# A change to a kernel

A Trainium2 kernel in raw Bass. Each change is traced through the code before it is run; then its result is given, and at the end why.

## The inputs

From the reference program:

~~~python
D_MODEL = 1024
BATCH = 1
SEQ = 256
DEPTH = 1
GRID_W = 64
CTX_LEN = 256
EPS = 1e-6
ROPE_THETA = 10000.0
Q_BLOCK = 128
DIFF_HEADS = 4
DIFF_HEAD_DIM = 64
DIFF_V_DIM = 2 * DIFF_HEAD_DIM
DIFF_WIDTH = DIFF_HEADS * DIFF_V_DIM
DIFF_SCALE = DIFF_HEAD_DIM ** -0.5
MLA_HEADS = 4
MLA_NOPE = 128
MLA_ROPE = 64
MLA_V = 128
MLA_Q_RANK = 256
MLA_KV_RANK = 128
MLA_WIDTH = MLA_HEADS * MLA_V
MLA_SCALE = (MLA_NOPE + MLA_ROPE) ** -0.5
MIX_WIDTH = DIFF_WIDTH + MLA_WIDTH
ROPE_PAIRS = DIFF_HEAD_DIM // 4
IN_SPLITS = (DIFF_HEADS * 2 * DIFF_HEAD_DIM,
             DIFF_HEADS * 2 * DIFF_HEAD_DIM,
             DIFF_HEADS * DIFF_V_DIM,
             MLA_Q_RANK,
             MLA_KV_RANK,
             MLA_ROPE)
IN_COLS = sum(IN_SPLITS)
N_EXPERTS = 32
TOP_K = 4
D_FF = 1024
SWIGLU_LIMIT = 7.0
SWIGLU_ALPHA = 1.702
MOE_BLOCK = 128
PLE_DIM = 256
MIX_WIDTH_2 = D_MODEL
POOL_WIDTH = MIX_WIDTH_2 // 2
POOL_WINDOWS = (2, 4, 8, 16)
N_POOL_GROUPS = len(POOL_WINDOWS)
def setup_inputs(seed=0):
    out = dict(first_inputs(seed))
    for name, value in second_inputs(seed + 1).items():
        if name != "x":
            out[name + "_2"] = value
    return out
def setup_inputs(seed=0):
    import zlib
    import numpy as np
    out = dict(_drawn_inputs(seed))
    spreads = {}
    factors = {'attn_norm_w': 3.856,
     'q_norm_w': 8.0,
     'kv_norm_w': 8.0,
     'lambda_q1': 4.064,
     'lambda_q2': 64.0,
     'lambda_k2': 3.886,
     'subln_w': 12.773,
     'router_b': 26.702,
     'b1': 28.535,
     'b2': 35.641,
     'attn_sinks_2': 5.295,
     'ln1_b_2': 2.892,
     'ln2_b_2': 3.158,
     'b_ple_gate_2': 8.0,
     'ffn_norm_w': 4.26}
    for name, (base, spread) in spreads.items():
        noise = np.random.default_rng([zlib.crc32(name.encode()), seed]).standard_normal(out[name].shape)
        drawn = base * np.exp(spread * noise) if base else spread * noise
        out[name] = __import__('jax').numpy.asarray(drawn.astype(out[name].dtype))
    for name, factor in factors.items():
        out[name] = (out[name] * factor).astype(out[name].dtype)
    return out
~~~

## The kernel

This version passes the check below. Parts that the changes do not touch are left out, as marked.

~~~python
from contextlib import ExitStack
import concourse.bass as bass
from concourse import mybir
F32 = mybir.dt.float32
F32R = mybir.dt.float32r
I32 = mybir.dt.int32
U32 = mybir.dt.uint32
ALU = mybir.AluOpType
ACT = mybir.ActivationFunctionType
AX = mybir.AxisListType.X
P = 128
D = 1024
KD = D // P
T = 256
NT = T // P
EPS = 1e-6
H = 4
DQ, DK, DV, CQ, CKV, KR = 0, 512, 1024, 1536, 1792, 1920
IN_COLS = 1984
Q_RANK, KV_RANK, NOPE, ROPE = 256, 128, 128, 64
DIFF_SCALE = 64 ** -0.5
MLA_SCALE = (NOPE + ROPE) ** -0.5
LAM_INIT = 0.8 - 0.6
KEYS = 2 * T
E = 32
TOP_K = 4
FF = 1024
CAP = 64
ROUNDS = T // CAP
LIMIT = 7.0
ALPHA = 1.702
IN2 = 1280
LN_EPS = 1e-5
DEEPNORM = 2.0 ** 0.25
FF2 = 4096
QH, KVH, HD = 8, 2, 64
SLOPES = [2.0 ** (-8.0 * (h + 1) / QH) for h in range(QH)]
SLOTS = 12
SLOT = 2048
ADA0 = [("ada0", k) for k in range(KD)]
W_IN = [("w_in", k) for k in range(KD)]
MLA = [("w_uq", 0), ("w_ukv", 0)]
ADA12 = [(f"ada{t}", k) for t in (1, 2) for k in range(KD)]
W_OUT = [("w_out", j) for j in range(4)]
FRONT = ADA0 + W_IN + MLA + ADA12 + W_OUT
PAIRS = E // 2
PAIR_BLOCKS = [("w1", k, i) for k in range(4) for i in range(2)] + [("w2", j, i) for j in range(2) for i in range(2)]
PAIR_CHUNKS = 2 * len(PAIR_BLOCKS)
N_FRONT = len(FRONT)
N_MOE = PAIRS * PAIR_CHUNKS
assert PAIR_CHUNKS == 2 * SLOTS
BACK = ([("w_in2", k) for k in range(KD)] + [("w_out2", j) for j in range(4)]
        + [("w_ple", 0)] + [("ff1", 0)] + [c for j in range(13) for c in (("ff1", j + 1), ("ff2", j))]
        + [("ff1", 14), ("gate", 0), ("ff2", 13), ("ff1", 15), ("gate", 1), ("ff2", 14), ("ff2", 15), ("gate", 2), ("gate", 3)])
CHUNK = {c: n for n, c in enumerate(FRONT)}
CHUNK.update({c: N_FRONT + N_MOE + n for n, c in enumerate(BACK)})
ROUNDED = 4
BACK_SLOTS = SLOTS - ROUNDED
QKV = (512, IN2)
POOLED = (0, 512)
SPLIT = [c for c in BACK if c[0] != "w_ple"]
SPLIT[KD:KD] = [("w_in2u", k) for k in range(KD)]
IN_RING_HI = [c for c in SPLIT if c[0] not in ("gate", "w_in2u")]
SPLIT_IN_BLOCK = [[c for c in (("ff1", j + 2), ("ff2", j + 1)) if c in SPLIT] for j in range(16)]
SPLIT_IN_BLOCK[12:] = [[("ff1", 14), ("gate", 0), ("ff2", 13)], [("ff1", 15), ("gate", 1), ("ff2", 14)],
                       [("ff2", 15), ("gate", 2)], [("gate", 3)]]
HELD = 3
AHEAD = 3
SPLIT_BY_POOL = list(range(AHEAD)) + [SPLIT.index(("w_out2", 0)), SPLIT.index(("w_out2", 2))]
SPLIT_BY_DVE = [n for n in range(len(SPLIT)) if n not in SPLIT_BY_POOL]
FIRST_OUT2 = SPLIT.index(("w_out2", 0))
FIRST_FF = FIRST_OUT2 + 4
N_BEFORE = N_FRONT + N_MOE
FREED_BY_PAIR = [(n % SLOTS, n) for n in range(N_BEFORE - SLOTS, N_BEFORE) if n % SLOTS < BACK_SLOTS]
SLOT_OF, USE_OF, AFTER = {}, {}, {}
# ... lines 76 to 83 left out
SPLIT_FROM = 2
HALVES = [(0, SLOT // 2), (SLOT // 2, IN_COLS)]
N_PROJ = CHUNK[("w_in", KD - 1)] + 1
# ... lines 87 to 89 left out
FRONT_TILES = (
# ... lines 91 to 96 left out
UNITS = [("d", h, t) for h in range(H) for t in range(NT)] + [("m", h, t) for h in range(H) for t in range(NT)]
PRODUCTS_IN_STEP = {4: [0], 5: [1], 6: [2], 7: [3], 8: [4], 9: [5, 6], 10: [7]}
# ... lines 99 to 112 left out
def skewed_order(n_units):
    order = []
    for i in range(n_units + 3):
        for what, u in (("score", i), ("mix", i - 1), ("turn", i - 2), ("value", i - 3)):
            if 0 <= u < n_units:
                order.append((what, u))
    return order
# ... lines 120 to 129 left out
ROUTER_TILES = ["x1T0_0", "x1T0_1", "router_row", "router_shift", "parts0", "logits0", "x1T1_0", "x1T1_1", "logits1", "rank"]
FRONT_TILES += ROUTER_TILES
UNITS2 = [(h, b) for h in range(QH // 2) for b in reversed(range(NT))]
BACK_TILES = [f"xT{t}_{j}" for t in range(NT) for j in range(2)] + [f"in{t}_{n}" for t in range(NT) for n in (1, 2)]
BACK_TILES += ["in0_0", "in1_0", "kT", "qT0", "qT1"]
SECOND_TILES = []
# ... lines 136 to 139 left out
SECOND_BANKS = (5, 2, 3, 4, 0, 1)
HEAD_OF_WIDE = {"h1T0_0": 6, "h1T0_1": 7, "ple0_0": 1, "ple0_1": 2, "ple1_0": 5, "ple1_1": 0, "h1T1_0": 3, "h1T1_1": 4}
GATE_TILES = {"gate0_0": 0, "gate0_1": 1, "gate1_0": 2, "gate1_1": 6, "gate1_2": 7}
GATES = [(0, 0, 512), (0, 512, 1024), (1, 0, 512), (1, 512, 768), (1, 768, 1024)]
def place_tiles():
    held, at = [0] * 8, {}
    def put(name, bank):
        at[name] = (bank, held[bank])
        held[bank] += 1
    for part in (FRONT_TILES, BACK_TILES):
# ... lines 150 to 166 left out
GATE_BANKS, UP_BANKS, GATHER_BANKS, OUT_BANKS = (0, 1), (2, 3), (4, 5), (6, 7)
TURN_BANKS, SHARE_BANK, MIX_BANKS = GATE_BANKS, UP_BANKS[0], GATHER_BANKS
def build(nc, a, out):
    with ExitStack() as ctx:
        address = {}
        def sb(name, shape, dt=F32):
            t = ctx.enter_context(nc.sbuf_tensor(name, shape, dt))
            size = 4
            for n in shape[1:]:
                size *= n
            address[name] = nc.sbuf_base - size
            return t
        def over(name, shape, place, skip=0):
            return nc.alloc_sbuf_tensor_at(name, shape, F32, offset=address[place] + 4 * skip)
        sems, count = {}, {}
        def sem(name):
            if name not in sems:
                sems[name] = ctx.enter_context(nc.semaphore(name))
                count[name] = 0
            return sems[name]
        banks = [ctx.enter_context(nc.psum_tensor(f"bank{i}", [P, 512], F32)) for i in range(8)]
        ring = sb("ring", [P, SLOTS, SLOT])
# ... lines 189 to 261 left out
        ahead = lamv[0:2 * E, 0:2, :].rearrange("p a c -> p (a c)")
        evens = lamv[0:2 * E, 2, 0:PAIRS]
        out2 = o[:, 0, :]
        gs = mrows[:, 1:3, :].rearrange("p a n -> p (a n)")
# ... lines 266 to 268 left out
        actT = dq[:].rearrange("p a (j s) -> p (a j) s", j=4)
# ... lines 270 to 327 left out
        def full(name):
            return sem(f"bank_full{tile_at[name][0]}")
        def drained(name):
            return sem(f"bank_drained{tile_at[name][0]}")
        def use(name):
            return tile_at[name][1]
        def bank(name):
            return banks[tile_at[name][0]]
        def claim(pe, name):
            if use(name):
                pe.wait_ge(drained(name), use(name))
            return bank(name)
        def take(eng, name):
            eng.wait_ge(full(name), use(name) + 1)
            return bank(name)
        def wait_read(eng, name):
            eng.wait_ge(drained(name), use(name) + 1)
        def stepper(eng, link):
            def step(ins, name=None, tile=None, wait=True):
                if tile is not None:
                    s, v = drained(tile), use(tile) + 1
                else:
                    s = sem(name or link)
                    count[name or link] += 1
                    v = count[name or link]
                ins.then_inc(s, 1)
                if wait:
                    eng.wait_ge(s, v)
            return step
        def ring_wait(eng, chunk):
            eng.wait_ge(sem(f"landed{SLOT_OF[chunk]}"), 16 * USE_OF[chunk])
        def slot(chunk):
            return ring[:, SLOT_OF[chunk], :]
        def used_wait(eng, chunk):
# ... lines 362 to 374 left out
            else:
                eng.wait_ge(sem("ring_freed"), CHUNK[chunk] + 1)
        def in_hi(k, lo, hi):
            if k == 0:
                return in_hi_d[:, lo:hi] if hi <= SLOT // 2 else in_hi_e[:, lo - SLOT // 2:hi - SLOT // 2]
            if k == 1:
                return in_hi_c[:, lo:hi]
            n = k - SPLIT_FROM
            return in_hi_a[:, n, lo:hi] if n < SLOTS - KD else in_hi_b[:, n - (SLOTS - KD), lo:hi]
        def splits_at(j):
            return [SPLIT.index(c) for c in SPLIT_IN_BLOCK[j]]
        def hi_of(n):
            gate_homes = [gate_hi_a[:, 0, :], gate_hi_a[:, 1, :], gate_hi_b[:], gate_hi_c[:]]
            kind, j = SPLIT[n]
            if kind == "w_in2":
                return qkv_hi[:, j, :]
            if kind == "w_in2u":
                return w_lo[:, SLOT_OF["w_in2", j], IN2:IN2 + POOLED[1]]
            return gate_homes[j] if kind == "gate" else w_hi[:, IN_RING_HI.index(SPLIT[n]) % ROUNDED, :]
        def of_ring(n):
            kind, j = SPLIT[n]
            cols = {"w_in2": QKV, "w_in2u": POOLED}.get(kind, (0, SLOT))
            return ("w_in2", j) if kind == "w_in2u" else (kind, j), slice(*cols)
        def round_weights(act, n):
            chunk, cols = of_ring(n)
            if SPLIT[n] in IN_RING_HI[KD:]:
                used_wait(act, IN_RING_HI[IN_RING_HI.index(chunk) - ROUNDED])
            ring_wait(act, chunk)
            act.activation(hi_of(n).bitcast(F32R), slot(chunk)[:, cols], ACT.Copy).then_inc(sem("w_rounded"), 1)
        def rest_of_weights(eng, n):
            chunk, cols = of_ring(n)
            eng.wait_ge(sem("w_rounded"), n + 1)
            eng.tensor_tensor(w_lo[:, SLOT_OF[chunk], cols].bitcast(F32R), slot(chunk)[:, cols], hi_of(n), ALU.subtract)\
                .then_inc(sem("w_split_pool" if n in SPLIT_BY_POOL else "w_split"), 1)
        def split_weights(pe, part):
            n = SPLIT.index(part)
            if n in SPLIT_BY_POOL:
                pe.wait_ge(sem("w_split_pool"), SPLIT_BY_POOL.index(n) + 1)
            else:
                pe.wait_ge(sem("w_split"), SPLIT_BY_DVE.index(n) + 1)
            chunk, cols = of_ring(n)
            return (hi_of(n).bitcast(F32R), w_lo[:, SLOT_OF[chunk], cols].bitcast(F32R))
        def source(kind, k):
# ... lines 418 to 434 left out
            if kind == "w_out":
                return a["w_out"][0, k * 2 * P:(k + 1) * 2 * P, :].rearrange("(k p) n -> p k n", p=P), slice(0, SLOT), 2
        def load_chunk(sp, chunk):
            src, cols, parts = source(*chunk)
            dst = slot(chunk)[:, cols]
            if parts:
                dst = dst.rearrange("p (k n) -> p k n", k=parts)
            b = CHUNK[chunk] - N_BEFORE
            if b >= BACK_SLOTS:
                used_wait(sp, BACK[b - BACK_SLOTS])
            elif AFTER[chunk] > 0:
                sp.wait_ge(sem("ring_freed"), AFTER[chunk])
            sp.dma_start(dst, src).then_inc(sem(f"landed{SLOT_OF[chunk]}"), 16)
        def max_no(u, c):
            return sum(2 if k == "d" else 1 for k, _, _ in UNITS[:u]) + c + 1
        MAIN, OVER = "", "over_"
        def moe(name, which):
            return sem(which + name)
        def mine(i):
            return slice(CAP * i, CAP * i + CAP)
        def freed_by(n, i, which):
            return n * PAIR_CHUNKS + ((N_FRONT if which == MAIN else SLOTS) + i + 1)
        def block_slot(i):
            return (N_FRONT + 2 * i) % SLOTS
        def by_twos(x, turned=False):
            if turned:
                return x.rearrange("p (k r s) -> p k r s", k=2, r=2)
            return x.rearrange("p (k s r) -> p k r s", k=2, r=2)
        def by_fours(x):
            return x.rearrange("p (s r) -> p r s", r=4)
        def load_most(eng):
            wait_read(eng, "rank")
            return eng.value_load(most_i[0:1, 0:1], min_val=0, max_val=T)
        def pair_loads(sp, n, pair, which):
            for i, (kind, k, second) in enumerate(PAIR_BLOCKS):
                expert = pair * 2 + second
                if kind == "w1":
                    src = a["w1"][0, expert, k * 2 * P:(k + 1) * 2 * P, :].rearrange("(p r) n -> p (r n)", p=P)
                else:
                    src = a["w2"][0, expert, k * 4 * P:(k + 1) * 4 * P, :].rearrange("(p r) n -> p (r n)", p=P)
                s = block_slot(i)
                sp.wait_ge(moe("ring_freed", which),
                           n * PAIR_CHUNKS + ((N_FRONT if which == MAIN else SLOTS) + 2 * i + 2 - SLOTS))
                sp.dma_start(ring[:, s:s + 2, :].rearrange("p a n -> p (a n)"), src)\
                    .then_inc(moe(f"block_landed{s // 2}", which), 16)
        def sp_overflow(sp):
            count_ = load_most(sp)
            with sp.If(count_ > CAP):
                sp.wait_ge(sem("ring_freed"), N_FRONT + N_MOE)
                for r in range(1, ROUNDS):
                    with sp.If(count_ > r * CAP):
                        with sp.Fori(0, PAIRS) as pair:
                            pair_loads(sp, pair + (r - 1) * PAIRS, pair, OVER)
                        sp.wait_ge(moe("ring_freed", OVER), SLOTS + r * N_MOE)
        def block_landed(pe, n, i, which):
            pe.wait_ge(moe(f"block_landed{block_slot(i) // 2}", which), (n * 2 + (2 * i // SLOTS + 1)) * 16)
        def rows_of(i, rows):
            s = block_slot(i)
            return ring[:, s:s + 2, :].rearrange("p a n -> p (a n)").rearrange("p (r n) -> p r n", r=rows)
        def gather(pe, n, which, y_read):
            pe.wait_ge(moe("sel_ready", which), n + 1)
            if y_read is not None:
                pe.wait_ge(moe("y_added", which), y_read)
            for k in range(KD):
                if y_read is None and k % 4 == 0:
                    pe.wait_ge(sem("hf_done"), 3 + k // 4)
                for t in range(NT):
                    m = pe.matmul(banks[GATHER_BANKS[k // 4]][:, k % 4 * P:(k % 4 + 1) * P], hf[:, t, k * P:(k + 1) * P],
                                  sel[:, t, :], start=t == 0, stop=t == 1, skip_group_check=True)
                if k % 4 == 3:
                    m.then_inc(moe("xt_full", which), 1)
        def hidden(pe, n, which):
            for k in range(KD):
                at = k // 2 * 2
                if k % 4 == 0:
                    pe.wait_ge(moe("xt_read", which), n * 2 + (k // 4 + 1))
                if k % 2 == 0:
                    for i in range(2):
                        block_landed(pe, n, at + i, which)
                for q, bank_no in enumerate(GATE_BANKS + UP_BANKS):
                    for i in range(2):
                        m = pe.matmul(banks[bank_no][mine(i), :], gathered[:, k, mine(i)],
                                      rows_of(at + i, 2)[:, k % 2, q * 512:(q + 1) * 512],
                                      start=k == 0, stop=k == KD - 1, skip_group_check=True)
                    if k == KD - 1 and q == 1:
                        m.then_inc(moe("gate_full", which), 1)
                if k % 2 == 1:
                    m.then_inc(moe("ring_freed", which), 4)
                if k == 5:
                    pe.wait_ge(sem("bias_split"), 2)
                    pe.wait_ge(moe("selg_ready", which), n + 1)
                    for q, bank_no in enumerate(GATE_BANKS + UP_BANKS):
                        m = pe.matmul(banks[bank_no][:], pick[:].bitcast(F32R),
                                      b1rows[:, q * 512:(q + 1) * 512].bitcast(F32R),
                                      start=False, stop=False, skip_group_check=True)
        def pe_rest(pe, n, which, ahead):
            for half in range(2):
                pe.wait_ge(moe("gated", which), n * 2 + (half + 1))
                for j in range(4):
                    m = pe.transpose(banks[TURN_BANKS[half]][:, j * P:(j + 1) * P],
                                     act_rows[:, half * 4 + j, :], ident[:])
                m.then_inc(moe("turned", which), 1)
                if half == 0:
                    pe.wait_ge(moe("selg_ready", which), n + 1)
                    for t in range(NT):
                        m = pe.transpose(banks[SHARE_BANK][:, t * P:(t + 1) * P], selg[:, t, :], ident[:])
                    m.then_inc(moe("share_full", which), 1)
            for j in range(2):
                pe.wait_ge(moe("act_read", which), n * 2 + (j + 1))
                for i in range(2):
                    block_landed(pe, n, 8 + 2 * j + i, which)
                for c in range(2):
                    for r in range(4):
                        for i in range(2):
                            k = 4 * j + r
                            m = pe.matmul(banks[OUT_BANKS[c]][mine(i), :], actT[:, k, mine(i)],
                                          rows_of(8 + 2 * j + i, 4)[:, r, c * 512:(c + 1) * 512],
                                          start=k == 0, stop=k == KD - 1, skip_group_check=True)
                    if j == 1 and c == 0:
                        m.then_inc(moe("out_half", which), 1)
                m.then_inc(moe("ring_freed", which), 4)
                if j == 0:
                    for c in range(2):
                        pe.matmul(banks[OUT_BANKS[c]][:], pick[:].bitcast(F32R),
                                  b2rows[:, c * 512:(c + 1) * 512].bitcast(F32R),
                                  start=False, stop=False, skip_group_check=True)
            pe.wait_ge(moe("share_read", which), n + 1)
            pe.wait_ge(moe("xt_read", which), n * 2 + (2 + 2 * ahead))
            for q in range(4):
                t, c = divmod(q, 2)
                if q < 2:
                    pe.wait_ge(moe("out_read", which), n * 2 + (c + 1))
                else:
                    pe.wait_ge(moe("y_added", which), n * 4 + q)
                pe.matmul(banks[MIX_BANKS[c]][:], selgT[:, t * P:(t + 1) * P], out2[:, c * 512:(c + 1) * 512],
                          start=True, stop=True, skip_group_check=True).then_inc(moe("mixed", which), 1)
        def gather_out(act, n, which):
            for j in range(2):
                act.wait_ge(moe("xt_full", which), n * 2 + (j + 1))
                act.activation(gathered[:, 4 * j:4 * j + 4, :],
                               banks[GATHER_BANKS[j]][:].rearrange("p (k s) -> p k s", k=4), ACT.Copy)\
                    .then_inc(moe("xt_read", which), 1)
        def sigmoids(act, n, which):
            for half in range(2):
                cols = slice(half * 512, half * 512 + 512)
                act.wait_ge(moe("gate_clipped", which), n * 2 + (half + 1))
                act.activation(sg[:, cols], gs[:, cols], ACT.Sigmoid, scale=ALPHA).then_inc(moe("sigmoid", which), 1)
        def act_rest(act, n, which):
            for half in range(2):
                act.wait_ge(moe("turned", which), n * 2 + (half + 1))
                act.activation(actT[:, 4 * half:4 * half + 4, :],
                               banks[TURN_BANKS[half]][:].rearrange("p (j s) -> p j s", j=4), ACT.Copy)\
                    .then_inc(moe("act_read", which), 1)
            act.wait_ge(moe("share_full", which), n + 1)
            act.activation(selgT, banks[SHARE_BANK][:, 0:T], ACT.Copy).then_inc(moe("share_read", which), 1)
        def select(dve, n, pair, which):
            for t in range(NT):
                for i in range(2):
                    m = dve.tensor_scalar(sel[:, t, mine(i)], iota_s, slots[:, t, bass.ds(pair * 2 + i, 1)], None,
                                          ALU.is_equal)
            m.then_inc(moe("sel_ready", which), 1)
        def dve_pair(dve, n, pair, which):
            for t in range(NT):
                for i in range(2):
                    m = dve.tensor_scalar(selg[:, t, mine(i)], iota_s, slots[:, t, bass.ds(pair * 2 + i, 1)],
                                          gates[:, t, bass.ds(pair * 2 + i, 1)], ALU.is_equal, ALU.mult)
            dve.tensor_scalar(pick[:].bitcast(F32R), ahead, evens[:, bass.ds(pair, 1)], None, ALU.is_equal)\
                .then_inc(moe("selg_ready", which), 1)
            dve.wait_ge(moe("gate_full", which), n + 1)
            for half in range(2):
                dve.tensor_scalar(gs[:, half * 512:half * 512 + 512], banks[GATE_BANKS[half]][:], LIMIT, None, ALU.min)\
                    .then_inc(moe("gate_clipped", which), 1)
            dve.wait_ge(moe("ring_freed", which), freed_by(n, 2 * KD - 1, which))
            for half in range(2):
                cols = slice(half * 512, half * 512 + 512)
                dve.tensor_scalar(us[:, cols], banks[UP_BANKS[half]][:], LIMIT, -LIMIT, ALU.min, ALU.max)\
                    .then_inc(moe("up_clipped", which), 1)
            for half in range(2):
                cols = slice(half * 512, half * 512 + 512)
                dve.wait_ge(moe("gate_clipped", which), n * 2 + (half + 1))
                dve.wait_ge(moe("up_clipped", which), n * 2 + (half + 1))
                dve.scalar_tensor_tensor(out=us[:, cols], in0=us[:, cols], scalar=1.0, in1=gs[:, cols],
                                         op0=ALU.add, op1=ALU.mult).then_inc(moe("up_gate", which), 1)
                dve.wait_ge(moe("up_gate", which), n * 2 + (half + 1))
                dve.wait_ge(moe("sigmoid", which), n * 2 + (half + 1))
                dve.tensor_tensor(act_rows[:, half * 4:half * 4 + 4, :], by_fours(us[:, cols]), by_fours(sg[:, cols]), ALU.mult)\
                    .then_inc(moe("gated", which), 1)
            for c in range(2):
                if c == 0:
                    dve.wait_ge(moe("out_half", which), n + 1)
                else:
                    dve.wait_ge(moe("ring_freed", which), freed_by(n, PAIR_CHUNKS - 1, which))
                cols = slice(c * 512, c * 512 + 512)
                dve.tensor_tensor(out2[:, cols], banks[OUT_BANKS[c]][:], gf[:, cols], ALU.mult)\
                    .then_inc(moe("out_read", which), 1)
            for q in range(4):
                t, c = divmod(q, 2)
                dve.wait_ge(moe("mixed", which), n * 4 + (q + 1))
                cols = slice(c * 512, c * 512 + 512)
                dve.tensor_tensor(x2[:, t, cols], x2[:, t, cols], banks[MIX_BANKS[c]][:], ALU.add)\
                    .then_inc(moe("y_added", which), 1)
        block = ctx.enter_context(nc.Block())
        @block.sync
        def _(sp):
            sp.dma_start(xc[:, 0:2, :], a["ctx"][0].rearrange("(t p) d -> p t d", p=P)).then_inc(sem("ctx_in"), 16)
            sp.dma_start(xc[:, 2:4, :], a["x"][0].rearrange("(t p) d -> p t d", p=P)).then_inc(sem("x_in"), 16)
            for chunk in FRONT:
                load_chunk(sp, chunk)
            with sp.Fori(0, PAIRS) as pair:
                pair_loads(sp, pair, pair, MAIN)
            sp_overflow(sp)
            for chunk in BACK:
                load_chunk(sp, chunk)
            for n, (t, lo, hi) in enumerate(GATES):
                sp.wait_ge(sem("out_done"), n + 1)
                sp.dma_start(out[0, t * P:(t + 1) * P, lo:hi], x2[:, t, lo:hi]).then_inc(sem("stored"), 16)
            sp.wait_ge(sem("stored"), 16 * len(GATES))
        @block.gpsimd
        def _(pool):
# ... lines 654 to 661 left out
            def load_biases(t):
                for i in range(2):
                    src = a["b_ada"][0, t * SLOT:(t + 1) * SLOT].rearrange("(q n) -> q n", q=4)
                    pool.dma_start(mrows[i:97 + i:32, t, :], src).then_inc(sem("bada_in" if t else "bada0_in"), 16)
            load_biases(0)
            pool.dma_start(rb[:], a["router_b"]).then_inc(sem("router_in"), 16)
# ... lines 668 to 735 left out
        def _(act):
            step = stepper(act, "act_link")
            def load(dst, src, name, inc=16):
                act.dma_start(dst, src).then_inc(sem(name), 16)
            load(small[0:8, :], a["c"][0].rearrange("(r n) -> r n", n=P), "c_in")
            load(small[8:16, :], a["c_ctx"].rearrange("(r n) -> r n", n=P), "c_in")
# ... lines 742 to 760 left out
                    act.wait_ge(sem("ring_freed"), KD)
# ... lines 762 to 829 left out
            def residual_turned(t, j):
                b = take(act, f"x1T{t}_{j}")
                step(act.activation(x1T[:, 4 * j:4 * j + 4, t * P:(t + 1) * P], b[:].rearrange("p (k t) -> p k t", k=4),
                                    ACT.Copy), tile=f"x1T{t}_{j}")
# ... lines 834 to 851 left out
                                    accum_out=topx[:, t, 1:2]), "topx_done")
            gather_out(act, 0, MAIN)
            act.wait_ge(sem("bias_in"), 64)
            for rows, raw in ((b1rows, b1raw), (b2rows, b2raw)):
                step(act.activation(rows[:].bitcast(F32R), raw, ACT.Copy), "bias_rounded", wait=False)
            most_act = load_most(act)
            with act.Fori(0, PAIRS) as pair:
                sigmoids(act, pair, MAIN)
                gather_out(act, pair + 1, MAIN)
                act_rest(act, pair, MAIN)
            with act.If(most_act > CAP):
                with act.Fori(1, ROUNDS) as r:
                    with act.If(most_act > r * CAP):
                        with act.Fori(0, PAIRS) as pair:
                            n = (r - 1) * PAIRS + pair
                            gather_out(act, n, OVER)
                            sigmoids(act, n, OVER)
                            act_rest(act, n, OVER)
                act.wait_ge(sem("over_done"), 1)
            def preload_sqrt():
                step(act.activation(stat[:, 56:57], stat[:, 4:5], ACT.Sqrt))
            for n in range(AHEAD):
                act.wait_ge(moe("ring_freed", MAIN), freed_by(PAIRS - 1, 18 + n, MAIN))
                round_weights(act, n)
            preload_sqrt()
            for t in range(NT):
                act.wait_ge(moe("y_added", MAIN), 4 * PAIRS - 1 + 2 * t)
                step(act.activation(xn[:, 1, :], x2[:, t, :], ACT.Square, accum_out=stat[:, t:t + 1]), "ss3_done")
                act.wait_ge(sem("ms_done"), 6 + t)
                step(act.activation(stat[:, 4 + t:5 + t], stat[:, 2 + t:3 + t], ACT.Sqrt), "root_done")
            def transposed(name, dst, k, scale=1.0):
                b = take(act, name)
                step(act.activation(dst, b[:].rearrange("p (k t) -> p k t", k=k), ACT.Copy, scale=scale), tile=name)
            def rounded(name, dst, k=2):
                b = take(act, name)
                step(act.activation(dst.bitcast(F32R), b[:].rearrange("p (k t) -> p k t", k=k), ACT.Copy), "tile_rounded",
                     wait=False)
            for t in range(NT):
                for j in range(2):
                    rounded(f"xT{t}_{j}", x_hi[:, 4 * j:4 * j + 4, t * P:(t + 1) * P], 4)
                if t == 0:
                    act.wait_ge(moe("ring_freed", MAIN), freed_by(PAIRS - 1, 18 + AHEAD, MAIN))
            for n in range(AHEAD, FIRST_OUT2):
                round_weights(act, n)
# ... lines 896 to 927 left out
            def embedded(n):
                t, c = divmod(n, 2)
                name = f"ple{t}_{c}"
                step(act.activation(ple[:, t, c * 512:(c + 1) * 512], take(act, name)[:], ACT.Copy), tile=name)
# ... lines 932 to 966 left out
        def _(dve):
            step = stepper(dve, "dve_link")
            V = nc.vector
# ... lines 970 to 992 left out
            def modulate(k):
                wait_read(dve, f"hT{k}")
                for i in (1, 0):
                    at = hT[:, k, 0:T] if i else hT[:, k, T:KEYS]
                    step(V.tensor_scalar(at, at, scol[:, i, k:k + 1], modT[:, i, k:k + 1], ALU.mult, ALU.add),
                         "hT_done", wait=False)
# ... lines 999 to 1155 left out
            def choose(t):
                b = take(dve, f"logits{t}")
                step(V.scalar_tensor_tensor(out=logit[:, t, :], in0=b[:, 0:E], scalar=stat[:, 6 + t:7 + t], in1=router_shift[:],
                                            op0=ALU.mult, op1=ALU.add), tile=f"logits{t}")
                step(V.max(top[:, t, :], logit[:, t, :]))
                step(V.tensor_scalar(topx[:, t, 0:1], top[:, t, 0:1], -1.0, None, ALU.mult), "top_done")
                step(V.max_index(top_at[:, t, :], top[:, t, :], logit[:, t, :]))
                step(V.tensor_copy(top_atf[:, t, :], top_at[:, t, :]))
                step(V.tensor_tensor(hot[:, t], iota_e[:].unsqueeze(1).broadcast_to([P, TOP_K, E]),
                                     top_atf[:, t, 0:TOP_K].unsqueeze(2).broadcast_to([P, TOP_K, E]), ALU.is_equal))
                step(V.tensor_reduce(chosen[:, t, :], hot[:, t].rearrange("p k e -> p e k"), AX, ALU.add), "chosen_done")
# ... lines 1167 to 1196 left out
            def second_rows(half):
                for n in (2 * half, 2 * half + 1):
                    cols = slice(n * 256, n * 256 + 256)
                    step(V.scalar_tensor_tensor(out=hf[:, 1, cols].rearrange("p (r s) -> p r s", r=2),
                                                in0=x1_scaled[:, cols].rearrange("p (s r) -> p r s", r=2), scalar=stat[:, 7:8],
                                                in1=bc[:, 1, cols].rearrange("p (s r) -> p r s", r=2),
                                                op0=ALU.mult, op1=ALU.add), "hf_done" if n % 2 else None)
# ... lines 1204 to 1221 left out
            step(V.tensor_copy(evens, evens_i))
            for n, (rows, raw) in enumerate(((b1rows, b1raw), (b2rows, b2raw))):
                dve.wait_ge(sem("bias_rounded"), n + 1)
                step(V.tensor_tensor(rows[E:2 * E, :].bitcast(F32R), raw[E:2 * E, :], rows[E:2 * E, :], ALU.subtract),
                     "bias_split", wait=False)
            most_dve = load_most(dve)
            with dve.Fori(0, PAIRS) as pair:
                dve.wait_ge(moe("xt_full", MAIN), pair * 2 + 2)
                select(dve, pair + 1, pair + 1, MAIN)
                dve_pair(dve, pair, pair, MAIN)
            with dve.If(most_dve > CAP):
                with dve.Fori(1, ROUNDS) as r:
                    with dve.If(most_dve > r * CAP):
                        V.tensor_scalar(iota_s, iota_s, float(CAP), None, ALU.add).then_inc(moe("next_round", OVER), 1)
                        with dve.Fori(0, PAIRS) as pair:
                            n = (r - 1) * PAIRS + pair
                            dve.wait_ge(moe("next_round", OVER), r)
# ... lines 1239 to 1251 left out
            def rest_of(name, dst, hi, k=2):
                b = take(dve, name)
                count["rests"] = count.get("rests", 0) + 1
                dve.wait_ge(sem("tile_rounded"), count["rests"])
                step(V.tensor_tensor(dst.bitcast(F32R), b[:].rearrange("p (k t) -> p k t", k=k), hi, ALU.subtract),
                     tile=name)
# ... lines 1258 to 1368 left out
        def _(pe):
            def mm(out_, lhsT, rhs, first, last):
                return pe.matmul(out_, lhsT, rhs, start=first, stop=last, skip_group_check=True)
            def mm3(out_, lhsT, rhs, first, last):
                (ah, al), (bh, bl) = lhsT, rhs
                mm(out_, ah, bh, first, False)
                mm(out_, ah, bl, False, False)
                return mm(out_, al, bh, False, last)
            freed = sem("ring_freed")
# ... lines 1378 to 1413 left out
            def proj(b, t, c, k, whole, first, last):
                lo = 512 * c if c < 3 else (CKV if t < 2 else CQ)
                hi = 512 * (c + 1) if c < 3 else IN_COLS
                out_ = b[:, 0:hi - lo]
                if whole:
                    return mm(out_, hT[:, k, t * P:(t + 1) * P], slot(("w_in", k))[:, lo:hi], first, last)
                w = (in_hi(k, lo, hi), in_lo[k][:, lo:hi])
                return mm3(out_, [v[:, k, t * P:(t + 1) * P].bitcast(F32R) for v in (tok_hi, tok_lo)],
                           [v.bitcast(F32R) for v in w], first, last)
# ... lines 1423 to 1577 left out
            def turn_residual(t, j):
                b = claim(pe, f"x1T{t}_{j}")
                for kk in range(4):
                    k = 4 * j + kk
                    m = pe.transpose(b[:, kk * P:(kk + 1) * P], xc[:, 2 + t, k * P:(k + 1) * P], ident[:])
                m.then_inc(full(f"x1T{t}_{j}"), 1)
            def router_product(b, t, ks):
                for k in ks:
                    if k % 4 == 0:
                        wait_read(pe, f"x1T{t}_{k // 4}")
                    m = mm(b[:, 0:E], x1T[:, k, t * P:(t + 1) * P], rw_scaled[:, k, :], k == 0, k == KD - 1)
                return m
            bw = {(t, n): claim(pe, f"wo{t}_{n}") for t in range(NT) for n in range(2)}
            for t in range(NT):
                for j in range(4):
# ... lines 1593 to 1596 left out
                    elif j == 1:
# ... lines 1598 to 1602 left out
                        for k in range(KD):
                            mm(b[0:1, 0:E], columns[:, 0, k:k + 1], rw[:, k, :], k == 0, False)
                        mm(b[0:1, 0:E], ones[0:1, 0:1], rb[:], False, True).then_inc(full("router_row"), 1)
                    elif j == 2:
                        wait_read(pe, "router_row")
# ... lines 1608 to 1616 left out
                    elif j == 3:
                        wait_read(pe, "parts0")
                        mm(claim(pe, "logits0")[:, 0:E], logit_parts, folder, True, True).then_inc(full("logits0"), 1)
                    w = slot(n_).rearrange("p (k n) -> p k n", k=2)
                    for n in range(2):
# ... lines 1622 to 1629 left out
            def keep_running(n):
                for _ in range(n):
                    mm(bank("parts0")[:, T:2 * T], ident[:], xc[:, 2, 0:T], True, True)
# ... lines 1633 to 1650 left out
            mm(b[:, 2 * E:3 * E], ones[:], chosen[:, 0, :], True, False)
            mm(b[:, 2 * E:3 * E], ones[:], chosen[:, 1, :], False, True).then_inc(full("rank"), 1)
            keep_running(2)
            for name in ROUTER_TILES[:-1]:
                wait_read(pe, name)
            gather(pe, 0, MAIN, None)
            wait_read(pe, "rank")
            most_pe = load_most(pe)
            with pe.Fori(0, PAIRS) as pair:
                hidden(pe, pair, MAIN)
                gather(pe, pair + 1, MAIN, pair * 4 + 1)
                pe_rest(pe, pair, MAIN, 1)
            pe.sem_inc(moe("ring_freed", OVER), SLOTS)
            with pe.If(most_pe > CAP):
                pe.wait_ge(moe("y_added", MAIN), 4 * PAIRS + 1)
                with pe.Fori(1, ROUNDS) as r:
                    with pe.If(most_pe > r * CAP):
                        with pe.Fori(0, PAIRS) as pair:
                            n = (r - 1) * PAIRS + pair
# ... lines 1670 to 1672 left out
                            pe.wait_ge(moe("y_added", OVER), 4 * n + 5)
            pe.wait_ge(moe("mixed", MAIN), 4 * PAIRS)
            pe.sem_inc(sem("moe_used"), 1)
            def turn_one(name, src, ready, t):
                for j in range(2):
                    pe.wait_ge(sem(ready), NT * t + 1 + j)
                    b = claim(pe, f"{name}{t}_{j}")
                    for i in range(4):
                        k = 4 * j + i
                        m = pe.transpose(b[:, i * P:(i + 1) * P], src[:, t, k * P:(k + 1) * P], ident[:])
                    m.then_inc(full(f"{name}{t}_{j}"), 1)
# ... lines 1684 to 1714 left out
            for k in range(KD):
# ... lines 1716 to 1723 left out
                if k < KD - 1:
                    m.then_inc(freed, 1)
            def out_product(b, j, t, n, parts=(0, 1)):
                w = [v.rearrange("p (k n) -> p k n", k=2) for v in split_weights(pe, ("w_out2", j))]
                for kk in parts:
                    k = 2 * j + kk
                    m = mm3(b[:], [v[:, k, t * P:(t + 1) * P].bitcast(F32R) for v in (x_hi, x_lo)],
                            [v[:, kk, n * 512:(n + 1) * 512] for v in w], k == 0, k == KD - 1)
                return m
            def turn_half(j):
                for u in range(4 * j, 4 * j + 4):
                    wait_read(pe, f"vw{u}")
                b = claim(pe, f"oT{j}")
                for i in range(2):
                    for t in range(NT):
                        k = 2 * j + i
                        m = pe.transpose(b[:, i * T + t * P:i * T + (t + 1) * P], o2[:, t, k * P:(k + 1) * P], ident[:])
                m.then_inc(full(f"oT{j}"), 1)
# ... lines 1742 to 1745 left out
            for what, u in second_order(len(UNITS2)):
                h, blk = UNITS2[u]
                w = 2 * P if blk else P + 1
                if what == "score":
# ... lines 1750 to 1755 left out
                    for i in range(2):
                        rows = slice(HD * i, HD * i + HD)
                        mm(b[i][:, 1:w], q2T[rows, h, blk * P:(blk + 1) * P], k2T[rows, h // 2, blk:blk + w - 1], False, True)                            .then_inc(full(f"sw{u}_{i}"), 1)
                elif what == "turn":
                    wait_read(pe, f"sw{u}_0")
# ... lines 1761 to 1807 left out
            def turn_p():
                b = claim(pe, "plT")
                for k in range(2):
                    for t in range(NT):
                        m = pe.transpose(b[:, k * T + t * P:k * T + (t + 1) * P], p_tok[:, t, k * P:(k + 1) * P], ident[:])
                m.then_inc(full("plT"), 1)
# ... lines 1814 to 1842 left out
            def wide_part(j):
                if j == 0:
                    for t in range(NT):
                        for i in range(2):
                            wait_read(pe, f"h1T{t}_{i}")
                w = [v.rearrange("p (k n) -> p k n", k=KD) for v in split_weights(pe, ("ff1", j))]
                b = claim(pe, f"part{j}")
                for i in range(2):
                    for k in range(KD):
                        m = mm3(b[:, i * T:(i + 1) * T], [v[:, k, i * P:(i + 1) * P] for v in w],
                                [v[:, k, :].bitcast(F32R) for v in (x_hi, h_lo)], k == 0, k == KD - 1)
                m.then_inc(full(f"part{j}"), 1)
# ... lines 1855 to 1877 left out
            def gate_product(b, j, t, lo, hi, first):
                w = [v.rearrange("p (k n) -> p k n", k=2) for v in split_weights(pe, ("gate", j))]
                for kk in range(2):
                    k = 2 * j + kk
                    m = mm3(b[:, 0:hi - lo], [v[:, k, t * P:(t + 1) * P].bitcast(F32R) for v in (x_hi, h_lo)],
                            [v[:, kk, lo:hi] for v in w], first and k == 0, k == KD - 1)
                return m
# ... lines 1885 to 1899 left out
INPUTS = [
# ... lines 1901 to 1905 left out
def shape_tables():
# ... lines 1907 to 1909 left out
    col = np.tile(np.arange(grid_w, dtype=np.float32), T // grid_w)
# ... lines 1911 to 1928 left out
def kernel(**inputs):
# ... lines 1930 to 1935 left out
    for name in INPUTS + list(tables):
        v = np.ascontiguousarray(inputs[name] if name in inputs else tables[name])
        arrays[f"in_{name}"] = v
        args[name] = nc.dram_tensor(f"in_{name}", v.shape, mybir.dt.from_np(v.dtype), kind="ExternalInput").ap()
    out = nc.dram_tensor("out", (1, T, D), F32, kind="ExternalOutput").ap()
# ... lines 1941 to 1943 left out
~~~

## The check

Each version is built for the chip and then run in the instruction-level simulator with its race detector on. The run must end, and the outputs must be finite and agree with the reference within bounds. A version can fail by a data race, a semaphore race, a deadlock, NaN or inf, wrong values, a read of memory that it has not written, or a refusal by the build. The simulator fills memory that was never written with NaN and refuses most reads of bytes that still belong to an earlier tile.

## Change 1, to the kernel above

~~~diff
--- before.py
+++ after.py
@@ -465,8 +465,8 @@
         def load_most(eng):
             wait_read(eng, "rank")
             return eng.value_load(most_i[0:1, 0:1], min_val=0, max_val=T)
-        def pair_loads(sp, n, pair, which):
-            for i, (kind, k, second) in enumerate(PAIR_BLOCKS):
+        def pair_loads(sp, n, pair, which, halved=False):
+            for i, (kind, k, second) in enumerate(PAIR_BLOCKS[0:6] if halved else PAIR_BLOCKS):
                 expert = pair * 2 + second
                 if kind == "w1":
                     src = a["w1"][0, expert, k * 2 * P:(k + 1) * 2 * P, :].rearrange("(p r) n -> p (r n)", p=P)
@@ -477,6 +477,24 @@
                            n * PAIR_CHUNKS + ((N_FRONT if which == MAIN else SLOTS) + 2 * i + 2 - SLOTS))
                 sp.dma_start(ring[:, s:s + 2, :].rearrange("p a n -> p (a n)"), src)\
                     .then_inc(moe(f"block_landed{s // 2}", which), 16)
+        def last_loads(sp):
+            n = PAIRS - 1
+            pair_loads(sp, n, n, MAIN, halved=True)
+            for at, whole in ((6, False), (8, True), (10, False)):
+                for half in range(1 if whole else 2):
+                    for i in (at, at + 1):
+                        kind, k, second = PAIR_BLOCKS[i]
+                        r, name = (2, "w1") if kind == "w1" else (4, "w2")
+                        src = a[name][0, 2 * n + second, k * r * P:(k + 1) * r * P, :].rearrange("(p r) n -> p (r n)", p=P)
+                        s = block_slot(i)
+                        if half == 0:
+                            sp.wait_ge(sem("ring_freed"), n * PAIR_CHUNKS + N_FRONT + 2 * i + 2 - SLOTS)
+                        if whole:
+                            sp.dma_start(ring[:, s:s + 2, :].rearrange("p a n -> p (a n)"), src)\
+                                .then_inc(sem(f"block_landed{s // 2}"), 16)
+                        else:
+                            sp.dma_start(ring[:, s + half, :], src[:, half * SLOT:(half + 1) * SLOT])\
+                                .then_inc(sem(f"block_landed{s // 2}" if half else "half_landed"), 16)
         def sp_overflow(sp):
             count_ = load_most(sp)
             with sp.If(count_ > CAP):
@@ -491,6 +509,7 @@
         def rows_of(i, rows):
             s = block_slot(i)
             return ring[:, s:s + 2, :].rearrange("p a n -> p (a n)").rearrange("p (r n) -> p r n", r=rows)
+        QUARTERS = [(q, (GATE_BANKS + UP_BANKS)[q]) for q in (0, 2, 1, 3)]
         def gather(pe, n, which, y_read):
             pe.wait_ge(moe("sel_ready", which), n + 1)
             if y_read is not None:
@@ -503,21 +522,23 @@
                                   sel[:, t, :], start=t == 0, stop=t == 1, skip_group_check=True)
                 if k % 4 == 3:
                     m.then_inc(moe("xt_full", which), 1)
-        def hidden(pe, n, which):
+        def hidden(pe, n, which, halved=False):
             for k in range(KD):
                 at = k // 2 * 2
                 if k % 4 == 0:
                     pe.wait_ge(moe("xt_read", which), n * 2 + (k // 4 + 1))
-                if k % 2 == 0:
+                if halved and k == KD - 2:
+                    pe.wait_ge(sem("half_landed"), 32)
+                elif k % 2 == 0 or halved and k == KD - 1:
                     for i in range(2):
                         block_landed(pe, n, at + i, which)
-                for q, bank_no in enumerate(GATE_BANKS + UP_BANKS):
+                for q, bank_no in QUARTERS:
                     for i in range(2):
                         m = pe.matmul(banks[bank_no][mine(i), :], gathered[:, k, mine(i)],
                                       rows_of(at + i, 2)[:, k % 2, q * 512:(q + 1) * 512],
                                       start=k == 0, stop=k == KD - 1, skip_group_check=True)
-                    if k == KD - 1 and q == 1:
-                        m.then_inc(moe("gate_full", which), 1)
+                    if k == KD - 1 and q == 2:
+                        m.then_inc(moe("first_full", which), 1)
                 if k % 2 == 1:
                     m.then_inc(moe("ring_freed", which), 4)
                 if k == 5:
@@ -527,7 +548,7 @@
                         m = pe.matmul(banks[bank_no][:], pick[:].bitcast(F32R),
                                       b1rows[:, q * 512:(q + 1) * 512].bitcast(F32R),
                                       start=False, stop=False, skip_group_check=True)
-        def pe_rest(pe, n, which, ahead):
+        def pe_rest(pe, n, which, ahead, halved=False):
             for half in range(2):
                 pe.wait_ge(moe("gated", which), n * 2 + (half + 1))
                 for j in range(4):
@@ -541,17 +562,22 @@
                     m.then_inc(moe("share_full", which), 1)
             for j in range(2):
                 pe.wait_ge(moe("act_read", which), n * 2 + (j + 1))
-                for i in range(2):
-                    block_landed(pe, n, 8 + 2 * j + i, which)
-                for c in range(2):
-                    for r in range(4):
+                parts = [(0, 1), (2, 3)] if halved and j == 1 else [(0, 1, 2, 3)]
+                for part in parts:
+                    if len(parts) == 2 and part[0] == 0:
+                        pe.wait_ge(sem("half_landed"), 64)
+                    else:
                         for i in range(2):
-                            k = 4 * j + r
-                            m = pe.matmul(banks[OUT_BANKS[c]][mine(i), :], actT[:, k, mine(i)],
-                                          rows_of(8 + 2 * j + i, 4)[:, r, c * 512:(c + 1) * 512],
-                                          start=k == 0, stop=k == KD - 1, skip_group_check=True)
-                    if j == 1 and c == 0:
-                        m.then_inc(moe("out_half", which), 1)
+                            block_landed(pe, n, 8 + 2 * j + i, which)
+                    for c in range(2):
+                        for r in part:
+                            for i in range(2):
+                                k = 4 * j + r
+                                m = pe.matmul(banks[OUT_BANKS[c]][mine(i), :], actT[:, k, mine(i)],
+                                              rows_of(8 + 2 * j + i, 4)[:, r, c * 512:(c + 1) * 512],
+                                              start=k == 0, stop=k == KD - 1, skip_group_check=True)
+                        if j == 1 and c == 0 and part[-1] == 3:
+                            m.then_inc(moe("out_half", which), 1)
                 m.then_inc(moe("ring_freed", which), 4)
                 if j == 0:
                     for c in range(2):
@@ -600,17 +626,16 @@
                                           gates[:, t, bass.ds(pair * 2 + i, 1)], ALU.is_equal, ALU.mult)
             dve.tensor_scalar(pick[:].bitcast(F32R), ahead, evens[:, bass.ds(pair, 1)], None, ALU.is_equal)\
                 .then_inc(moe("selg_ready", which), 1)
-            dve.wait_ge(moe("gate_full", which), n + 1)
-            for half in range(2):
-                dve.tensor_scalar(gs[:, half * 512:half * 512 + 512], banks[GATE_BANKS[half]][:], LIMIT, None, ALU.min)\
-                    .then_inc(moe("gate_clipped", which), 1)
-            dve.wait_ge(moe("ring_freed", which), freed_by(n, 2 * KD - 1, which))
             for half in range(2):
                 cols = slice(half * 512, half * 512 + 512)
+                if half == 0:
+                    dve.wait_ge(moe("first_full", which), n + 1)
+                else:
+                    dve.wait_ge(moe("ring_freed", which), freed_by(n, 2 * KD - 1, which))
+                dve.tensor_scalar(gs[:, cols], banks[GATE_BANKS[half]][:], LIMIT, None, ALU.min)\
+                    .then_inc(moe("gate_clipped", which), 1)
                 dve.tensor_scalar(us[:, cols], banks[UP_BANKS[half]][:], LIMIT, -LIMIT, ALU.min, ALU.max)\
                     .then_inc(moe("up_clipped", which), 1)
-            for half in range(2):
-                cols = slice(half * 512, half * 512 + 512)
                 dve.wait_ge(moe("gate_clipped", which), n * 2 + (half + 1))
                 dve.wait_ge(moe("up_clipped", which), n * 2 + (half + 1))
                 dve.scalar_tensor_tensor(out=us[:, cols], in0=us[:, cols], scalar=1.0, in1=gs[:, cols],
@@ -640,8 +665,9 @@
             sp.dma_start(xc[:, 2:4, :], a["x"][0].rearrange("(t p) d -> p t d", p=P)).then_inc(sem("x_in"), 16)
             for chunk in FRONT:
                 load_chunk(sp, chunk)
-            with sp.Fori(0, PAIRS) as pair:
+            with sp.Fori(0, PAIRS - 1) as pair:
                 pair_loads(sp, pair, pair, MAIN)
+            last_loads(sp)
             sp_overflow(sp)
             for chunk in BACK:
                 load_chunk(sp, chunk)
@@ -855,10 +881,12 @@
             for rows, raw in ((b1rows, b1raw), (b2rows, b2raw)):
                 step(act.activation(rows[:].bitcast(F32R), raw, ACT.Copy), "bias_rounded", wait=False)
             most_act = load_most(act)
-            with act.Fori(0, PAIRS) as pair:
+            with act.Fori(0, PAIRS - 1) as pair:
                 sigmoids(act, pair, MAIN)
                 gather_out(act, pair + 1, MAIN)
                 act_rest(act, pair, MAIN)
+            sigmoids(act, PAIRS - 1, MAIN)
+            act_rest(act, PAIRS - 1, MAIN)
             with act.If(most_act > CAP):
                 with act.Fori(1, ROUNDS) as r:
                     with act.If(most_act > r * CAP):
@@ -1225,10 +1253,11 @@
                 step(V.tensor_tensor(rows[E:2 * E, :].bitcast(F32R), raw[E:2 * E, :], rows[E:2 * E, :], ALU.subtract),
                      "bias_split", wait=False)
             most_dve = load_most(dve)
-            with dve.Fori(0, PAIRS) as pair:
+            with dve.Fori(0, PAIRS - 1) as pair:
                 dve.wait_ge(moe("xt_full", MAIN), pair * 2 + 2)
                 select(dve, pair + 1, pair + 1, MAIN)
                 dve_pair(dve, pair, pair, MAIN)
+            dve_pair(dve, PAIRS - 1, PAIRS - 1, MAIN)
             with dve.If(most_dve > CAP):
                 with dve.Fori(1, ROUNDS) as r:
                     with dve.If(most_dve > r * CAP):
@@ -1656,10 +1685,12 @@
             gather(pe, 0, MAIN, None)
             wait_read(pe, "rank")
             most_pe = load_most(pe)
-            with pe.Fori(0, PAIRS) as pair:
+            with pe.Fori(0, PAIRS - 1) as pair:
                 hidden(pe, pair, MAIN)
                 gather(pe, pair + 1, MAIN, pair * 4 + 1)
                 pe_rest(pe, pair, MAIN, 1)
+            hidden(pe, PAIRS - 1, MAIN, halved=True)
+            pe_rest(pe, PAIRS - 1, MAIN, 0, halved=True)
             pe.sem_inc(moe("ring_freed", OVER), SLOTS)
             with pe.If(most_pe > CAP):
                 pe.wait_ge(moe("y_added", MAIN), 4 * PAIRS + 1)
~~~

### Trace

1. The hunks, in order.
- `pair_loads` gains `halved`, which limits it to `PAIR_BLOCKS[0:6]`.
- `last_loads` is new. For pair 15 it loads blocks 6, 7 and 10, 11 in two halves each and blocks 8, 9 whole. First halves increment the new semaphore `half_landed`; the rest increment `block_landed*`.
- `QUARTERS` orders the banks 0, 2, 1, 3.
- `hidden` takes `halved`, uses that bank order, and signals `first_full` at q == 2 instead of `gate_full` at q == 1.
- `pe_rest` takes `halved` and splits j == 1 into two parts.
- `dve_pair` merges three loops over `half` into one.
- The SP, ACT, DVE and PE pair loops run 15 trips, with pair 15 peeled. Its look-ahead `gather`, `gather_out` and `select` are gone.

2. Constants. FRONT has 8 + 8 + 2 + 16 + 4 = 38 chunks, so `N_FRONT` is 38. `PAIR_CHUNKS` is 24 and `N_MOE` is 384. `block_slot(i)` is (38 + 2i) % 12: blocks 0 to 5 use slots 2, 4, 6, 8, 10, 0, and blocks 6 to 11 repeat them. When pair 15 begins, `ring_freed` stands at 38 + 15·24 = 398. PE adds 4 after k = 1, 3, 5, 7 and after each j: 402, 406, 410, 414, 418, 422. The final total 422 equals `N_FRONT + N_MOE`, so later waits on it keep their counts.

3. Do the half loads put the right bytes in place? `src` is [128, 4096] with r outermost in each row. For w1, r = 0 is columns 0 to 2047, which go to slot s, and r = 1 goes to s + 1. `rows_of(at + i, 2)[:, k % 2, ...]` reads r = 0 at k = 6 and r = 1 at k = 7. For w2, rows 0 and 1 of four lie in the first half, matching the part (0, 1). Placement is right.

4. Do the `block_landed` counts hold? Each of the six semaphores gets two increments of 16 per pair. In pair 15, blocks 0 to 5 bring them to 31·16 = 496. Blocks 6 to 11 each add 16 once, through the second half or the whole load, reaching 512. PE waits (30 + 2)·16 = 512 at k = 7, for blocks 8 and 9, and for the part (2, 3). The counts agree. Reuse is guarded because block i + 6 is issued only after PE has used block i.

5. Are slots freed before the split loads overwrite them? The waits are 398 + 2i − 10. Block 6 needs 400 and block 7 needs 402, both met after k = 1. Blocks 8 and 9 need 404 and 406, met after k = 3. Blocks 10 and 11 need 408 and 410, met after k = 5. The half == 1 loads follow their own half == 0 waits on SP. Slot reuse is safe.

6. What does `pe.wait_ge(sem("half_landed"), 32)` prove? Four DMAs increment that one semaphore by 16 each: the first halves of blocks 6, 7, 10 and 11. The wait is meant for 6 and 7 only. It is safe only if 10 and 11 cannot be issued before PE has passed it, or before SP has waited for the first halves of 6 and 7 to land.
Their gate is `ring_freed` ≥ 408 and ≥ 410. Those are met by the +4 on the last k = 5 matmul, which makes it 410. In PE order that increment precedes the bias matmuls and the k = 6 wait, so it does not depend on that wait.
SP does not wait for the landing of blocks 6 to 9 either; it waits on `ring_freed` alone between its `dma_start` lines. So SP may issue the first halves of 10 and 11 while those of 6 and 7 are still in flight and PE stands at the threshold 32.

7. Could queue order save it, since all of these are issued by SP? The Trainium skill's DMA page says a DMA's 16 counts are separate completions of up to 16 engines that finish independently, and that completion is not FIFO per issuing engine. It warns that with two DMAs in flight on one semaphore, a wait for the earlier one can pass early on the later one's counts.
Here one engine's increments for blocks 10 and 11 can stand in for a slower engine's for block 7. The value 32 can then appear with some partitions of slot 2 or 4 not yet landed. The k = 6 matmuls would read those bytes. The suspicion stands: different increments can meet this wait.

8. Is the second wait, `half_landed` ≥ 64, sound? Only four DMAs ever increment the semaphore, so 64 is their full sum. That wait is sound; only the intermediate one is ambiguous.

9. Bank order and `first_full`. At k = 7 banks 0 and 2 finish, and the q == 2 matmul signals. DVE half 0 reads banks 0 and 2 while PE writes 1 and 3. Half 1 waits for `ring_freed` of block 7's use, 414 for pair 15, which is on the last matmul into bank 3. Next `pe_rest` writes bank 0 (turn) and bank 2 (share) only after `gated`. That follows DVE's half 0 reads of both, through `gate_clipped` and `up_clipped`. No conflict there.

10. Removed look-ahead. `pe_rest(..., 0)` waits `xt_read` 30 + 2 = 32, which `gather_out` for pair 15 supplies in trip 14. The `gather` of pair 16 also carried `y_added` ≥ 61. `y_added` appears to start one ahead, consistent with `4 * PAIRS + 1`. For pair 15 the mixes at q = 0 and 1 now wait on `out_read` 31 and 32. DVE issues those increments after pair 14's four additions, in its strict FIFO.
For `x2`, PE in pair 14 already waited 58 and 59 at q = 2 and 3, covering t = 0. In pair 15, q = 2 and 3 wait 62 and 63, past pair 14's 60 and 61. No missing count shows. `sel` for pair 15 is written in trip 14, and `sel_ready` reaches 16 before `gather` of 15.

11. Deadlock check. At k = 6 PE needs blocks 6 and 7, issued after 402, which k = 1 gave. `pe_rest` j = 0 needs blocks 8 and 9, issued after 406. The last loads need 410. No cycle exists, so the run proceeds to the wait of step 6. The overflow round's bodies (partly left out) use the OVER names and do not bear on it.

12. Weighing. Placement, slot reuse, bank order and final counts close. The one fault is the shared `half_landed` with its intermediate threshold 32. The later increments are released by `ring_freed` at 410, before PE reaches that wait, so nothing orders them after it. Stale weights at k = 6 are only a possible consequence on some schedules. The missing order is there on every schedule, so the forecast is a semaphore race on `half_landed`.

Verdict before the run: it fails with a semaphore race (chance of passing: 8 in 100).

### Result

The version failed with a semaphore race.

~~~text
SemaphoreRace: SP (I-287) increments semaphore 121:half_landed from 32 to 48 and is not ordered after PE (I-4753)'s wait for it >= 32, which can be met by SP (I-277) (incremented it to 16), SP (I-279) (incremented it to 32) and also by SP (I-279) (incremented it to 32) and this update: on hardware the wait may pass after either.
~~~

## Trying a fix

Steps 6 and 7 found this fault. SP (I-277) and SP (I-279) are block 6 and 7 first halves, SP (I-287) is block 10's, raising `half_landed` from 32 to 48, and PE (I-4753) is the k = 6 wait. Blocks 10 and 11 need a separate semaphore, waited on at its full 32.

~~~diff
--- before.py
+++ after.py
@@ -495,5 +495,5 @@
                         else:
                             sp.dma_start(ring[:, s + half, :], src[:, half * SLOT:(half + 1) * SLOT])\
-                                .then_inc(sem(f"block_landed{s // 2}" if half else "half_landed"), 16)
+                                .then_inc(sem(f"block_landed{s // 2}" if half else "half_landed_" + name), 16)
         def sp_overflow(sp):
             count_ = load_most(sp)
@@ -529,5 +529,5 @@
                     pe.wait_ge(moe("xt_read", which), n * 2 + (k // 4 + 1))
                 if halved and k == KD - 2:
-                    pe.wait_ge(sem("half_landed"), 32)
+                    pe.wait_ge(sem("half_landed_w1"), 32)
                 elif k % 2 == 0 or halved and k == KD - 1:
                     for i in range(2):
@@ -566,5 +566,5 @@
                 for part in parts:
                     if len(parts) == 2 and part[0] == 0:
-                        pe.wait_ge(sem("half_landed"), 64)
+                        pe.wait_ge(sem("half_landed_w2"), 32)
                     else:
                         for i in range(2):
~~~

Each new semaphore receives exactly two increments of 16, and its only wait asks for the full 32, so no later DMA can stand in for a slower one. Issue order and slot gates are unchanged, so no deadlock is added. One more semaphore is used; number 121 suggests room. The remaining risk is a hidden fault after the peeled pair: the removed look-ahead waits, or the overflow and back-half code that is partly left out. Chance of passing: 85 in 100.

The patched version passed the check.

The run confirms that the split semaphores remove the race, with the peeled pair, bank order and half loads all kept; the patched version was not run on a chip. It cures the fault: each wait asks for its semaphore's full sum. It adds no wait and gives up no overlap, only one more semaphore. No run tested the other hunks alone.

## Why change 1 failed

When a `>=` wait counts DMAs' increments, an increment that it does not count must be ordered after that wait, or after the increments that it counts; the checker's message names the missing order after the wait, and the Trainium skill's DMA page warns of two DMAs in flight on one semaphore. Before the change each block signalled its own `block_landed*`, whose next load was gated behind PE's use of the earlier one. On a chip, k = 6 matmuls could read w1 bytes not yet landed; not run.

The trace in hindsight. The forecast was right, by the real cause. Step 6 decided it: the gates 408 and 410 are both met by the 410 after k = 5, ahead of the wait for 32. Step 7 rightly refused queue order as a closure, and step 8 rightly cleared 64. Step 10 rested on a guess about where `y_added` starts ("appears to start one ahead"), whose first increment is not printed. The patched version keeps the peeled pair, the bank order, the half placement and the `ring_freed` gates unchanged, so its pass settles those doubts for the checker.

To carry over. When several DMAs share a completion semaphore, check for each wait below the final sum whether every later DMA on that semaphore is ordered after that wait or after the increments that it counts; a slot-free gate that opens earlier does not provide this.
